# A change to a kernel

A Trainium2 kernel in Tile for eight cores. Each change is traced through the code before it is run; then its result is given, and at the end why.

## The inputs

From the reference program:

~~~python
D_MODEL = 1024
BATCH = 1
SEQ = 512
DEPTH = 1
CHUNK = 64
LEFT_CHUNKS = 8
BAND = LEFT_CHUNKS + 1
EPS = 1e-5
D_FF = 2816
SSD_HEADS = 16
SSD_HEAD_DIM = 64
SSD_INNER = SSD_HEADS * SSD_HEAD_DIM
SSD_GROUPS = 2
SSD_STATE = 128
CONV_WIDTH = 4
CONV_DIM = SSD_INNER + 2 * SSD_GROUPS * SSD_STATE
ATT_HEADS = 8
ATT_HEAD_DIM = 64
ATT_INNER = ATT_HEADS * ATT_HEAD_DIM
MAX_REL = 256
MIX_WIDTH = SSD_INNER + ATT_INNER
PROJ_DIM = SSD_INNER + CONV_DIM + SSD_HEADS + 3 * ATT_INNER
kernel_name = "hybrid_ssd_chunkattn_macaron_block"
_drawn_inputs = setup_float32
def setup_float32(seed: int = 0) -> dict:
    key = jax.random.key(0)
    ks = jax.random.split(key, 24)
    def nrm(k, shape, scale):
        return jax.random.normal(k, shape, jnp.float32) * scale
    def gain(k, n):
        return 1.0 + nrm(k, (DEPTH, n), 0.02)
    u = jax.random.uniform(ks[10], (DEPTH, SSD_HEADS), jnp.float32)
    dt0 = jnp.exp(u * (np.log(0.1) - np.log(0.001)) + np.log(0.001))
    dt_bias = dt0 + jnp.log(-jnp.expm1(-dt0))
    a_log = jnp.log(jax.random.uniform(ks[11], (DEPTH, SSD_HEADS), jnp.float32, 1.0, 16.0))
    return {
        "x": nrm(ks[0], (BATCH, SEQ, D_MODEL), 1.0),
        "ffn1_norm": gain(ks[1], D_MODEL),
        "ffn1_w_gate": nrm(ks[2], (DEPTH, D_MODEL, D_FF), D_MODEL ** -0.5),
        "ffn1_w_up": nrm(ks[3], (DEPTH, D_MODEL, D_FF), D_MODEL ** -0.5),
        "ffn1_w_down": nrm(ks[4], (DEPTH, D_FF, D_MODEL), D_FF ** -0.5),
        "mix_norm": gain(ks[5], D_MODEL),
        "w_in": nrm(ks[6], (DEPTH, D_MODEL, PROJ_DIM), D_MODEL ** -0.5),
        "conv_w": nrm(ks[7], (DEPTH, CONV_WIDTH, CONV_DIM), CONV_WIDTH ** -0.5),
        "conv_b": nrm(ks[8], (DEPTH, CONV_DIM), 0.02),
        "dt_bias": dt_bias,
        "a_log": a_log,
        "d_skip": 1.0 + nrm(ks[12], (DEPTH, SSD_HEADS), 0.1),
        "ssd_norm": gain(ks[13], SSD_INNER),
        "rel_bias": nrm(ks[14], (DEPTH, ATT_HEADS, 2 * MAX_REL + 1), 0.1),
        "w_out": nrm(ks[15], (DEPTH, MIX_WIDTH, D_MODEL), MIX_WIDTH ** -0.5),
        "ffn2_norm": gain(ks[16], D_MODEL),
        "ffn2_w_gate": nrm(ks[17], (DEPTH, D_MODEL, D_FF), D_MODEL ** -0.5),
        "ffn2_w_up": nrm(ks[18], (DEPTH, D_MODEL, D_FF), D_MODEL ** -0.5),
        "ffn2_w_down": nrm(ks[19], (DEPTH, D_FF, D_MODEL), D_FF ** -0.5),
        "final_norm": 1.0 + nrm(ks[20], (D_MODEL,), 0.02),
    }
def setup_float32(seed=0):
    import zlib
    import numpy as np
    out = dict(_drawn_inputs(seed))
    spreads = {}
    factors = {'ffn1_norm': 5.128,
     'mix_norm': 2.827,
     'conv_b': 13.781,
     'ssd_norm': 25.174,
     'rel_bias': 24.893,
     'ffn2_norm': 22.628,
     'final_norm': 25.744,
     'd_skip': 36.316}
    for name, (base, spread) in spreads.items():
        noise = np.random.default_rng([zlib.crc32(name.encode()), seed]).standard_normal(out[name].shape)
        drawn = base * np.exp(spread * noise) if base else spread * noise
        out[name] = __import__('jax').numpy.asarray(drawn.astype(out[name].dtype))
    for name, factor in factors.items():
        out[name] = (out[name] * factor).astype(out[name].dtype)
    return out
def setup_inputs():
    return {k: jnp.asarray(v).astype(jnp.bfloat16) for k, v in setup_float32(0).items()}
~~~

## The kernel

This version passes the check below. Parts that the changes do not touch are left out, as marked.

~~~python
from concourse import mybir, bass
BF = mybir.dt.bfloat16
F32 = mybir.dt.float32
ALU = mybir.AluOpType
ACT = mybir.ActivationFunctionType
AX = mybir.AxisListType
D = 1024
SEQ = 512
FF = 2816
FPC = FF // 8
MT = [(0, 128), (128, 128), (256, 96)]
PROJ = 4112
EPS = 1e-5
NEG = -1e30
ALL8 = [list(range(8))]
def input_shard_spec():
# ... lines 17 to 22 stand in the diff
    }
class K:
    def __init__(self, tc, ins, outs, groups):
        self.tc, self.nc, self.ins, self.out = tc, tc.nc, ins, outs[0]
        self.groups = groups
    def sb(self, shape, dt, name):
        return self.cp.tile(shape, dt, name=name)
    def masks(self):
# ... lines 31 to 36 left out
        self.identf = self.sb([128, 128], F32, "identf")
        g.memset(self.identf[:], 0.0)
        fill_where(self.identf[:], 128, 0, 1, -1, ALU.not_equal, 1.0)
        self.ident = self.sb([128, 128], BF, "ident")
# ... lines 41 to 43 left out
        fill_where(self.flip[:], 128, -127, 1, 1, ALU.not_equal, 1.0)
        self.tri = self.sb([128, 128], F32, "tri")
        g.memset(self.tri[:], 1.0)
# ... lines 47 to 53 stand in the diff
        fill_where(self.maskn[:], 128, 0, -1, 1, ALU.is_ge, NEG)
        self.mhalf = self.sb([128, 1], F32, "mhalf")
        g.memset(self.mhalf[:], -0.5)
        self.comb = {}
        for To in sorted({T // 8 for _, T in self.groups}):
# ... lines 59 to 64 left out
    def load_early(self):
        nc, ins = self.nc, self.ins
# ... lines 67 to 70 left out
        self.xown = []
        self.paced = []
        self.nrows = self.sb([32, 128], BF, "nrows")
        self.crows = self.sb([15, 128], BF, "crows")
        for gi, (t0, T) in enumerate(self.groups):
            To = T // 8
            C = 128 // To
            W = D // C
            xt = self.sb([128, W], BF, f"xown{gi}")
            for c in range(C):
                e, pid = ((sp, spid), (ac, apid))[c % 2]
                e.dma_start(out=xt[c * To : (c + 1) * To, :], in_=ins["x"][0, bass.ds(t0 + pid * To, To), c * W : (c + 1) * W])
            self.xown.append(xt)
# ... lines 84 to 91 stand in the diff
        ac, apid = nc.scalar, self.apid
        for i, n in enumerate(("ffn1_norm", "mix_norm", "ffn2_norm", "ssd_norm")):
            if i:
                ac.dma_start(out=self.nrows[8 * i : 8 * i + 8, :], in_=ins[n][0, :].rearrange("(k p) -> k p", p=128))
        rows = self.crows
# ... lines 97 to 100 left out
        self.hd = self.sb([128, 8], BF, "hd")
# ... lines 102 to 119 left out
        a = ext[0:1, 0:512]
        return bass.AP(a.tensor, a.offset, [[1, 128], [1, 512]])
# ... lines 122 to 131 stand in the diff
    def load_gu(self, f):
        for q in range(4):
            for j, n in enumerate(("gate", "up")):
                self.wdma(
# ... lines 136 to 146 stand in the diff
        self.wd[f] = ts
    def load_win(self):
        sp, p = self.nc.sync, self.spid
        w = self.ins["w_in"][0].rearrange("(k p) c -> p k c", p=128)
# ... lines 151 to 159 left out
        for n, parts, width in specs:
            t = self.sb([128, 8, width], BF, f"win_{n}")
            if n == "vd":
                self.nc.vector.memset(t[:, :, 0:64], 0.0)
            for o, off, cnt in parts:
                self.wdma(out=t[:, :, o : o + cnt], in_=w[:, :, bass.ds(off, cnt)])
            self.win[n] = t
# ... lines 167 to 173 stand in the diff
                in_=ins["w_out"][0, 256 * h : 256 * h + 256, :].rearrange("(r p) d -> p r d", p=128),
# ... lines 175 to 182 stand in the diff
        for gi, (t0, T) in enumerate(self.groups):
            To = T // 8
            C = 128 // To
            W = D // C
            t = self.sb([128, W], BF, f"fnw{gi}")
            for c in range(C):
                self.wdma(
                    out=t[c * To : (c + 1) * To, :],
                    in_=self.ins["final_norm"][c * W : (c + 1) * W].unsqueeze(0).to_broadcast([To, W]),
                )
            self.fnw.append(t)
    def prep0(self):
        nc = self.nc
        self.vec = self.sb([128, 47], F32, "vec")
        pv = self.ptp.tile([128, 1024], BF, name="tp")
        nc.tensor.transpose(pv[:, 0:8], self.nrows[0:8, :], self.ident[0:8, 0:8])
        nc.vector.tensor_copy(self.vec[:, 0:8], pv[:, 0:8])
    def prep(self):
        nc = self.nc
        for src, n, o in ((self.nrows[0:32, :], 24, 8), (self.crows[:], 15, 32)):
            n = src.shape[0]
            pv = self.ptp.tile([128, 1024], BF, name="tp")
            nc.tensor.transpose(pv[:, 0:n], src, self.ident[0:n, 0:n])
            lo = 8 if o == 8 else 0
# ... lines 207 to 219 stand in the diff
            nc.tensor.matmul(
                bb[:, (3 - d) * 128 : (4 - d) * 128],
# ... lines 222 to 226 left out
        self.bb = self.sb([128, 512], F32, "bb")
        nc.vector.tensor_copy(self.bb[:], bb[:])
        nc.vector.memset(self.bb[0:64, 448:512], NEG)
        self.pre = {}
        for n in "BCx":
            t = self.sb([128, 3 + SEQ], BF, f"pre_{n}")
            nc.gpsimd.memset(t[:, 0:3], 0.0)
            self.pre[n] = t
        self.tl = [self.sb([128, 4, 2, 32], BF, f"tl{i}") for i in range(2)]
        for t in self.tl:
# ... lines 237 to 245 stand in the diff
        self.cc.wait_inc(sem, inc, acquire=[dst[:]])
    def scatter(self, dst, src):
        sem = self.next_sem()
        inc = self.cc.remote_dma_broadcast_einops(dst[:], src[:], remote_sem=sem, rearrange="R p S f -> S p R f")
        self.cc.wait_inc(sem, inc, acquire=[dst[:]])
    def next_sem(self):
        s = self.cc.sems[self.semi]
        self.semi += 1
        return s
    def rstd_of(self, ms_psum, scale, tag):
        nc = self.nc
        ms = self.wp.tile([128, 1], F32, name=f"ms{tag}")
        nc.vector.tensor_scalar(ms[:], ms_psum, scale, EPS, ALU.mult, ALU.add)
        r = self.wp.tile([128, 1], F32, name=f"rstd{tag}")
        nc.gpsimd.tensor_tensor(r[:], ms[:], self.mhalf[:], ALU.pow)
# ... lines 261 to 291 stand in the diff
        self.gather(ha, hs)
        return ha
    def big(self, name):
        return self.shared[name]
    def ktiles(self, gi, ha):
        t0, T = self.groups[gi]
        To = T // 8
        C = 128 // To
        J = (D // C) // 128
        for j in range(J):
# ... lines 302 to 308 stand in the diff
        res = []
        for m, (o, n) in enumerate(MT):
            ps = []
            for which in range(2):
                p = self.pmm.tile([128, 512], F32, name="mm")
                kts = list(self.ktiles(gi, ha))
                for i, (kt, rhs) in enumerate(kts):
                    nc.tensor.matmul(
                        p[:n, :T],
                        lhsT=self.wgu[f][kt // 2][:, which, kt % 2, o : o + n],
                        rhs=rhs,
                        start=(i == 0),
# ... lines 321 to 334 stand in the diff
        To = T // 8
        C = 128 // To
        W = D // C
        acc = self.pacc.tile([128, 512], F32, name="acc")
        for m, (o, n) in enumerate(MT):
            for r in range(8):
                for c in range(C):
                    nc.tensor.matmul(
                        acc[c * To : (c + 1) * To, :W],
                        lhsT=grs[m][:, r, :],
                        rhs=self.wd[f][m][:, r, c * W : (c + 1) * W],
                        start=(m == 0 and r == 0),
                        stop=(m == 2 and r == 7),
                        skip_group_check=True,
                    )
# ... lines 350 to 356 stand in the diff
        nt = T // 128
        tt0 = t0 // 128
        cols = slice(t0, t0 + T)
        def proj(n, M):
            p = self.pmm.tile([128, 512], F32, name="mm")
# ... lines 362 to 499 stand in the diff
                pt[:, i * 128 : (i + 1) * 128], self.xT[:, t0 + i * 128 : t0 + (i + 1) * 128], self.ident[:]
            )
        nc.vector.tensor_tensor(
            self.xdt[:, tt0 : tt0 + nt].rearrange("p n (h d) -> p n h d", h=2),
# ... lines 504 to 508 left out
        for st in range(tt0 + nt):
            e, l0, N = Es[st, 0]
            pcb = self.pmm.tile([128, 512], F32, name="mm")
            nc.tensor.matmul(
                pcb[:, :N], lhsT=self.BT[:, st * 128 : (st + 1) * 128], rhs=self.CT[:, l0 : l0 + N], start=True, stop=True
# ... lines 514 to 525 stand in the diff
                _, l0, N = Es[st, h]
                nc.tensor.matmul(
                    py[h * 64 : (h + 1) * 64, l0 - t0 : l0 - t0 + N],
                    lhsT=self.xdt[:, st, h * 64 : (h + 1) * 64],
                    rhs=Ms[st, h][:],
                    start=(st == 0),
# ... lines 532 to 538 stand in the diff
        yr = self.big(f"yr{gi}")
        self.scatter(yr, yz)
        return yr, ar
    def mix_out(self, gi, yr, ar, xres):
        nc = self.nc
        t0, T = self.groups[gi]
        To = T // 8
        C = 128 // To
        W = D // C
        pa = self.pacc.tile([128, 512], F32, name="acc")
        for r in range(8):
# ... lines 550 to 564 stand in the diff
            for r in range(8):
# ... lines 566 to 583 stand in the diff
                    skip_group_check=True,
                )
        xo = self.xp.tile([128, W], F32, name=f"x2{gi}")
        nc.vector.scalar_tensor_tensor(xo[:], py[:, :W], rs[:, 0:1], xa[:], ALU.mult, ALU.add)
        return xo
    def finish(self, gi, x3):
        nc = self.nc
        t0, T = self.groups[gi]
        To = T // 8
        C = 128 // To
        W = D // C
        r = self.token_rstd(x3, To, W)
        fo = self.xp.tile([128, W], BF, name=f"fo{gi}")
        nc.vector.scalar_tensor_tensor(fo[:], x3[:], r[:, 0:1], self.fnw[gi][:], ALU.mult, ALU.mult)
        fa = self.big(f"ha{gi}")
        self.gather(fa, fo)
        o = self.out[0, t0 : t0 + T, :].rearrange("(r t) d -> t r d", t=To)
        for c in range(C):
            (nc.sync if c % 2 == 0 else nc.scalar).dma_start(
                out=o[:, :, c * W : (c + 1) * W], in_=fa[c * To : (c + 1) * To, :, :]
            )
    def run(self):
        tc, nc = self.tc, self.nc
        with (
            tc.sbuf_pool(name="const", bufs=1) as self.cp,
            tc.sbuf_pool(name="xchg", bufs=1) as self.xp,
            tc.sbuf_pool(name="work", bufs=2) as self.wp,
            tc.psum_pool(name="pmm", bufs=4) as self.pmm,
            tc.psum_pool(name="ptp", bufs=1) as self.ptp,
# ... lines 613 to 632 stand in the diff
                self.prep0()
# ... lines 634 to 640 stand in the diff
                self.CT = self.sb([128, SEQ], BF, "CT")
# ... lines 642 to 666 stand in the diff
~~~

## The check

Each version is built for the chip and then run in the instruction-level simulator with its race detector on. The run must end, and the outputs must be finite and agree with the reference within bounds. A version can fail by a data race, a semaphore race, a deadlock, NaN or inf, wrong values, a read of memory that it has not written, or a refusal by the build. The simulator fills memory that was never written with NaN and refuses most reads of bytes that still belong to an earlier tile. Tile gives a tile its slot at its first write; tiles of one tag take their slots in the order in which the code first writes them, while other ready work may be reordered; a deadlock over slots is found when the kernel is built.

## Change 1, to the kernel above

~~~diff
--- before.py
+++ after.py
@@ -17,6 +17,7 @@
     core = ("core_a", "core_b", "hbm")
     return {
         "ffn1_w_gate": (None, None, core),
+        "ffn1_w_down": (None, core, None),
         "ffn1_w_up": (None, None, core),
         "ffn2_w_gate": (None, None, core),
         "ffn2_w_up": (None, None, core),
@@ -47,7 +48,7 @@
         fill_where(self.tri[:], 128, 0, -1, 1, ALU.is_ge, 0.0)
         self.ones = self.sb([128, 128], F32, "ones")
         g.memset(self.ones[:], 1.0)
-        self.onesb = self.sb([128, 1], BF, "onesb")
+        self.onesb = self.sb([128, 128], BF, "onesb")
         g.memset(self.onesb[:], 1.0)
         self.maskn = self.sb([128, 128], BF, "maskn")
         g.memset(self.maskn[:], 0.0)
@@ -84,8 +85,8 @@
             if gi == 0:
                 ac.dma_start(out=self.nrows[0:8, :], in_=ins["ffn1_norm"][0, :].rearrange("(k p) -> k p", p=128))
         self.wgu = {}
-        for f in ("ffn1", "ffn2"):
-            self.wgu[f] = [self.sb([128, 2, 2, FPC], BF, f"{f}gu{q}") for q in range(4)]
+        self.wgu["ffn1"] = [self.sb([128, 2, 2, FPC], BF, f"gu{q}") for q in range(4)]
+        self.wgu["ffn2"] = self.wgu["ffn1"]
         self.load_gu("ffn1")
     def load_small(self):
         nc, ins = self.nc, self.ins
@@ -122,10 +123,10 @@
     def wdma(self, out, in_):
         d = self.nc.sync.dma_start(out=out, in_=in_)
         self.paced.append(d)
-        if len(self.paced) > 3:
+        if len(self.paced) > 2:
             self.tc.add_manual_dep(
                 d.ins,
-                self.paced[-4].ins.name,
+                self.paced[-3].ins.name,
                 mybir.DependencyInfo(mybir.DependencyClass.Sync, mybir.DependencyReason.DATA),
                 reason="pacing",
             )
@@ -136,11 +137,17 @@
                     out=self.wgu[f][q][:, j, :, :],
                     in_=self.ins[f"{f}_w_{n}"][0, q * 256 : (q + 1) * 256, :].rearrange("(k p) c -> p k c", p=128),
                 )
+    def load_down1(self):
+        self.wd1 = []
+        for m, (o, n) in enumerate(MT):
+            t = self.sb([n, D], BF, f"wd1{m}")
+            self.wdma(out=t[:], in_=self.ins["ffn1_w_down"][0, o : o + n, :])
+            self.wd1.append(t)
     def load_down(self, f):
         w = self.ins[f"{f}_w_down"][0].rearrange("(r f) d -> f r d", r=8)
         ts = []
         for m, (o, n) in enumerate(MT):
-            t = self.wd["ffn1"][m] if f == "ffn2" else self.sb([n, 8, D], BF, f"{f}d{m}")
+            t = self.sb([n, 8, D], BF, f"{f}d{m}")
             for h in range(4):
                 self.wdma(out=t[:, 2 * h : 2 * h + 2, :], in_=w[o : o + n, 2 * h : 2 * h + 2, :])
             ts.append(t)
@@ -167,7 +174,7 @@
     def load_late(self):
         sp, ins, nc = self.nc.sync, self.ins, self.nc
         self.wo = self.sb([128, 8, D], BF, "wo")
-        self.woa = self.sb([64, 8, D], BF, "woa")
+        self.woa = self.sb([128, 4, D], BF, "woa")
         for h in range(4):
             self.wdma(
                 out=self.wo[:, 2 * h : 2 * h + 2, :],
@@ -175,8 +182,8 @@
             )
         for h in range(2):
             self.wdma(
-                out=self.woa[:, 4 * h : 4 * h + 4, :],
-                in_=ins["w_out"][0, 1024 + 256 * h : 1280 + 256 * h, :].rearrange("(r p) d -> p r d", p=64),
+                out=self.woa[:, 2 * h : 2 * h + 2, :],
+                in_=ins["w_out"][0, 1024 + 256 * h : 1280 + 256 * h, :].rearrange("(r p) d -> p r d", p=128),
             )
     def load_final(self):
         self.fnw = []
@@ -207,13 +214,13 @@
             nc.vector.tensor_copy(self.vec[:, o : o + n - lo], pv[:, lo:n])
         self.cdiag = self.sb([128, 12, 128], BF, "cdiag")
         for i in range(12):
-            nc.gpsimd.tensor_scalar(self.cdiag[:, i, :], self.ident[:], self.vec[:, 32 + i : 33 + i], None, ALU.mult)
+            nc.vector.tensor_scalar(self.cdiag[:, i, :], self.ident[:], self.vec[:, 32 + i : 33 + i], None, ALU.mult)
         self.dsk = self.sb([128, 1], F32, "dsk")
         nc.vector.tensor_copy(self.dsk[:], self.hd[:, 4:5])
         self.dtb = self.sb([128, 2], F32, "dtb")
         nc.vector.tensor_copy(self.dtb[:], self.hd[:, 0:2])
         self.an = self.sb([128, 2], F32, "an")
-        nc.scalar.activation(self.an[:], self.hd[:, 2:4], ACT.Exp)
+        self.act(1, self.an[:], self.hd[:, 2:4], ACT.Exp)
         nc.vector.tensor_scalar(self.an[:], self.an[:], -1.0, None, ALU.mult)
         bb = self.pmm.tile([128, 512], F32, name="mm")
         for d in range(4):
@@ -237,9 +244,17 @@
             nc.gpsimd.memset(t[:], 0.0)
         nc.gpsimd.memset(self.tl[0][:, :, :, 3:6], 1.0)
         nc.gpsimd.memset(self.tl[1][:, :, :, 0:3], 1.0)
-    def prep_wo(self):
-        for r in range(8):
-            self.nc.vector.tensor_scalar(self.wo[:, r, :], self.wo[:, r, :], self.vec[:, 24 + r : 25 + r], None, ALU.mult)
+    def act(self, phase, *args, **kw):
+        d = self.nc.scalar.activation(*args, **kw)
+        self.phases.setdefault(phase, []).append(d)
+        for p in self.phases.get(phase - 1, []):
+            self.tc.add_manual_dep(
+                d.ins,
+                p.ins.name,
+                mybir.DependencyInfo(mybir.DependencyClass.NoSync, mybir.DependencyReason.DATA),
+                reason="table order",
+            )
+        return d
     def gather(self, dst, src):
         sem = self.next_sem()
         inc = self.cc.remote_dma_broadcast_einops(dst[:], src[:], remote_sem=sem, repeat="R p f -> S p R f")
@@ -261,31 +276,44 @@
         return r
     def token_rstd(self, xt, To, W):
         nc = self.nc
-        junk = self.xp.tile([128, W], BF, name="junk")
+        junk = self.wp.tile([128, W], BF, name="junk")
         ss = self.wp.tile([128, 1], F32, name="ss")
         nc.scalar.activation(junk[:], xt[:], ACT.Square, accum_out=ss[:])
         p = self.pacc.tile([128, 512], F32, name="sm")
         nc.tensor.matmul(p[:, 0:1], lhsT=self.comb[To][:], rhs=ss[:], start=True, stop=True)
         return self.rstd_of(p[:, 0:1], 1.0 / D, "t")
-    def norm_gather(self, gi, xt, vecofs, tag):
-        nc = self.nc
-        t0, T = self.groups[gi]
-        To = T // 8
-        C = 128 // To
-        W = D // C
-        J = W // 128
-        r = self.token_rstd(xt, To, W)
-        xn = self.xp.tile([128, W], BF, name="xn")
-        nc.vector.tensor_scalar(xn[:], xt[:], r[:, 0:1], None, ALU.mult)
+    def to_columns(self, gi, xt):
+        nc = self.nc
+        To = self.groups[gi][1] // 8
+        J = 8 * To // 128
         pt = self.ptp.tile([128, 1024], BF, name="tp")
         for j in range(J):
-            nc.tensor.transpose(pt[:, j * 128 : (j + 1) * 128], xn[:, j * 128 : (j + 1) * 128], self.ident[:])
-        hs = self.xp.tile([128, J * 128], BF, name=f"hs{tag}{gi}")
+            nc.tensor.transpose(pt[:, j * 128 : (j + 1) * 128], xt[:, j * 128 : (j + 1) * 128], self.ident[:])
+        xT = self.xp.tile([128, J * 128], BF, name=f"xT{gi}")
+        nc.vector.tensor_copy(xT[:], pt[:, 0 : J * 128])
+        return xT
+    def norm_gather(self, gi, xT, vecofs, tag):
+        nc = self.nc
+        To = self.groups[gi][1] // 8
+        C = 128 // To
+        J = 8 // C
+        sq = self.wp.tile([128, 8, To], BF, name="nsq")
+        nc.scalar.activation(sq[:].rearrange("p k t -> p (k t)"), xT[:], ACT.Square)
+        xw = self.wp.tile([128, J, C, To], BF, name="xw")
         w = self.vec[:, vecofs : vecofs + 8].rearrange("p (c j) -> p j c", c=C).unsqueeze(3).to_broadcast([128, J, C, To])
+        nc.vector.tensor_tensor(xw[:], xT[:].rearrange("p (j c t) -> p j c t", j=J, c=C), w, ALU.mult)
+        p = self.pacc.tile([128, 512], F32, name="sm")
+        for k in range(8):
+            nc.tensor.matmul(p[:, 0:To], lhsT=self.onesb[:], rhs=sq[:, k, :], start=(k == 0), stop=(k == 7))
+        ms = self.wp.tile([128, To], F32, name="nms")
+        nc.vector.tensor_scalar(ms[:], p[:, 0:To], 1.0 / D, EPS, ALU.mult, ALU.add)
+        r = self.wp.tile([128, To], F32, name="nrs")
+        nc.gpsimd.tensor_tensor(r[:], ms[:], self.mhalf[:].to_broadcast([128, To]), ALU.pow)
+        hs = self.xp.tile([128, J * 128], BF, name=f"hs{gi}")
         nc.vector.tensor_tensor(
-            hs[:].rearrange("p (j c t) -> p j c t", j=J, c=C),
-            pt[:, 0 : J * 128].rearrange("p (j c t) -> p j c t", j=J, c=C),
-            w,
+            hs[:].rearrange("p (k t) -> p k t", k=8),
+            xw[:].rearrange("p j c t -> p (j c) t"),
+            r[:].unsqueeze(1).to_broadcast([128, 8, To]),
             ALU.mult,
         )
         ha = self.big(f"ha{gi}")
@@ -302,7 +330,7 @@
             for c in range(C):
                 o = (j * C + c) * To
                 yield c * J + j, ha[:, :, o : o + To]
-    def ffn_up(self, gi, ha, f):
+    def ffn_up(self, gi, ha, f, phase):
         nc = self.nc
         t0, T = self.groups[gi]
         To = T // 8
@@ -321,14 +349,96 @@
                         stop=(i == 7),
                     )
                 ps.append(p)
-            s = self.wp.tile([128, 512], BF, name="silu")
-            nc.scalar.activation(s[:n, :T], ps[0][:n, :T], ACT.Silu)
+            s = self.wp.tile([128, T], BF, name="silu")
+            self.act(phase, s[:n, :T], ps[0][:n, :T], ACT.Silu)
             gt = self.xp.tile([n, 8, To], BF, name=f"gt{m}{gi}")
             nc.vector.tensor_tensor(gt[:].rearrange("p s t -> p (s t)"), s[:n, :T], ps[1][:n, :T], ALU.mult)
+            if f == "ffn1":
+                res.append(gt)
+                continue
             gr = self.big(f"gr{m}{gi}")
             self.scatter(gr, gt)
             res.append(gr)
         return res
+    def ffn1_down(self, gi, gts, xT):
+        nc = self.nc
+        T = self.groups[gi][1]
+        To = T // 8
+        C = 128 // To
+        J = 8 // C
+        order = [c * J + j for j in range(J) for c in range(C)]
+        pr = []
+        for half in range(2):
+            pt = self.xp.tile([128, 8, 4, To], BF, name=f"part{half}")
+            for pair in range(2):
+                ps = self.pmm.tile([128, 512], F32, name="mm")
+                for i in range(2):
+                    kt = order[4 * half + 2 * pair + i]
+                    for m, (o, n) in enumerate(MT):
+                        nc.tensor.matmul(
+                            ps[:, i * T : (i + 1) * T],
+                            lhsT=self.wd1[m][:, kt * 128 : (kt + 1) * 128],
+                            rhs=gts[m][:].rearrange("p s t -> p (s t)"),
+                            start=(m == 0),
+                            stop=(m == 2),
+                        )
+                dst = pt[:, :, 2 * pair : 2 * pair + 2, :].rearrange("p s k t -> p k s t")
+                src = ps[:, 0 : 2 * T].rearrange("p (k s t) -> p k s t", k=2, s=8)
+                if pair == 0:
+                    nc.vector.tensor_copy(dst, src)
+                else:
+                    nc.scalar.copy(dst, src)
+            r = self.big(f"pr{half}{gi}")
+            sem = self.next_sem()
+            inc = self.cc.remote_dma_broadcast_einops(
+                r[:],
+                pt[:].rearrange("p s k t -> p s (k t)"),
+                remote_sem=sem,
+                rearrange="R p S f -> S p R f",
+            )
+            self.cc.wait_inc(sem, inc, acquire=[r[:]])
+            pr.append(r)
+        x1 = self.xp.tile([128, 8 * To], F32, name=f"x1T{gi}")
+        sm = self.pacc.tile([128, 512], F32, name="sm")
+        for half in range(2):
+            cs = slice(half * 4 * To, (half + 1) * 4 * To)
+            for r in range(8):
+                nc.tensor.matmul(sm[:, cs], lhsT=self.ident[:], rhs=pr[half][:, r, :], start=(r == 0), stop=(r == 7))
+            nc.vector.scalar_tensor_tensor(x1[:, cs], sm[:, cs], 0.5, xT[:, cs], ALU.mult, ALU.add)
+        return x1
+    def to_rows(self, gi, x1T):
+        nc = self.nc
+        To = self.groups[gi][1] // 8
+        J = 8 * To // 128
+        p = self.pacc.tile([128, 512], F32, name="acc")
+        for j in range(J):
+            nc.tensor.transpose(p[:, j * 128 : (j + 1) * 128], x1T[:, j * 128 : (j + 1) * 128], self.identf[:])
+        xr = self.xp.tile([128, J * 128], F32, name=f"x1{gi}")
+        nc.scalar.copy(xr[:], p[:, : J * 128])
+        return xr
+    def rows_norm_gather(self, gi, x2, vecofs, tag):
+        nc = self.nc
+        To = self.groups[gi][1] // 8
+        C = 128 // To
+        W = D // C
+        J = W // 128
+        r = self.token_rstd(x2, To, W)
+        xn = self.wp.tile([128, W], BF, name="xn")
+        nc.vector.tensor_scalar(xn[:], x2[:], r[:, 0:1], None, ALU.mult)
+        pt = self.ptp.tile([128, 1024], BF, name="tp")
+        for j in range(J):
+            nc.tensor.transpose(pt[:, j * 128 : (j + 1) * 128], xn[:, j * 128 : (j + 1) * 128], self.ident[:])
+        hs = self.xp.tile([128, J * 128], BF, name=f"hs{gi}")
+        w = self.vec[:, vecofs : vecofs + 8].rearrange("p (c j) -> p j c", c=C).unsqueeze(3).to_broadcast([128, J, C, To])
+        nc.vector.tensor_tensor(
+            hs[:].rearrange("p (j c t) -> p j c t", j=J, c=C),
+            pt[:, 0 : J * 128].rearrange("p (j c t) -> p j c t", j=J, c=C),
+            w,
+            ALU.mult,
+        )
+        ha = self.big(f"ha{gi}")
+        self.gather(ha, hs)
+        return ha
     def ffn_down(self, gi, grs, f, xres, out_name):
         nc = self.nc
         t0, T = self.groups[gi]
@@ -350,7 +460,7 @@
         xo = self.xp.tile([128, W], F32, name=f"{out_name}{gi}")
         nc.vector.scalar_tensor_tensor(xo[:], acc[:, :W], 0.5, xres[:], ALU.mult, ALU.add)
         return xo
-    def mixer(self, gi, ha):
+    def mixer(self, gi, ha, exp_phase, silu_phase):
         nc = self.nc
         t0, T = self.groups[gi]
         To = T // 8
@@ -362,138 +472,154 @@
             for i, (kt, rhs) in enumerate(self.ktiles(gi, ha)):
                 nc.tensor.matmul(p[:M, :T], lhsT=self.win[n][:, kt, :M], rhs=rhs, start=(i == 0), stop=(i == 7))
             return p
-        p = proj("vd", 128)
-        dtr = self.xp.tile([2, 512], F32, name="dtr")
-        nc.vector.tensor_copy(dtr[:, :T], p[0:2, :T])
-        vT = self.xp.tile([128, 512], BF, name="vT")
-        nc.scalar.copy(vT[64:128, :T], p[64:128, :T])
-        ps = self.pacc.tile([128, 512], F32, name="sm")
-        for i in range(nt):
-            nc.tensor.transpose(ps[:, 2 * i : 2 * i + 2], dtr[:, i * 128 : (i + 1) * 128], self.identf[0:2, 0:2])
-        sh = [128, nt, 2]
-        v3 = lambda t: t[:].rearrange("p (n h) -> p n h", h=2)[:, 0:nt, :]
-        new = lambda n: self.wp.tile([128, 8], F32, name=n)
-        bc = lambda t: t[:].unsqueeze(1).to_broadcast(sh)
-        u, ab, ex, ln, mx = new("dt_u"), new("dt_ab"), new("dt_ex"), new("dt_ln"), new("dt_mx")
-        nc.vector.tensor_tensor(v3(u), ps[:, 0 : 2 * nt].rearrange("p (n h) -> p n h", h=2), bc(self.dtb), ALU.add)
-        nc.vector.scalar_tensor_tensor(ab[:, : 2 * nt], u[:, : 2 * nt], -1.0, u[:, : 2 * nt], ALU.mult, ALU.max)
-        nc.scalar.activation(ex[:, : 2 * nt], ab[:, : 2 * nt], ACT.Exp, scale=-1.0)
-        nc.scalar.activation(ln[:, : 2 * nt], ex[:, : 2 * nt], ACT.Ln, bias=1.0)
-        nc.vector.tensor_scalar(mx[:, : 2 * nt], u[:, : 2 * nt], 0.0, None, ALU.max)
         dt = self.dt[:, tt0 : tt0 + nt, :]
         da = self.da[:, tt0 : tt0 + nt, :]
-        nc.vector.tensor_tensor(dt, v3(mx), v3(ln), ALU.add)
-        nc.vector.tensor_tensor(da, dt, bc(self.an), ALU.mult)
-        pc = self.pacc.tile([128, 512], F32, name="sm")
-        for i in range(nt):
-            for j in range(tt0 + i + 1):
-                nc.tensor.matmul(
-                    pc[:, 2 * i : 2 * i + 2],
-                    lhsT=(self.tri if j == tt0 + i else self.ones)[:],
-                    rhs=self.da[:, j, :],
-                    start=(j == 0),
-                    stop=(j == tt0 + i),
-                )
-        acs = new("acs")
-        nc.vector.tensor_copy(acs[:, : 2 * nt], pc[:, : 2 * nt])
-        rem = acs
-        tlA, tlB = (t[:, tt0 : tt0 + nt] for t in self.tl)
-        for k in range(3):
-            nc.vector.tensor_copy(tlA[:, :, :, k], v3(rem))
-            nc.vector.tensor_scalar(tlB[:, :, :, 3 + k], tlA[:, :, :, k], -1.0, None, ALU.mult)
-            if k < 2:
-                r2 = new(f"acs_r{k}")
-                nc.vector.tensor_tensor(v3(r2), v3(rem), tlA[:, :, :, k], ALU.subtract)
-                rem = r2
-        for ab_i in range(2):
+        Es = {}
+        def exps():
+            p = proj("vd", 128)
+            dtr = self.wp.tile([2, T], F32, name="dtr")
+            nc.vector.tensor_copy(dtr[:, :T], p[0:2, :T])
+            vT = self.wp.tile([128, T], BF, name="vT")
+            nc.scalar.copy(vT[64:128, :T], p[64:128, :T])
+            ps = self.pacc.tile([128, 512], F32, name="sm")
+            for i in range(nt):
+                nc.tensor.transpose(ps[:, 2 * i : 2 * i + 2], dtr[:, i * 128 : (i + 1) * 128], self.identf[0:2, 0:2])
+            sh = [128, nt, 2]
+            v3 = lambda t: t[:].rearrange("p (n h) -> p n h", h=2)[:, 0:nt, :]
+            new = lambda n: self.wp.tile([128, 8], F32, name=n)
+            bc = lambda t: t[:].unsqueeze(1).to_broadcast(sh)
+            u, ab, ex, ln, mx = new("dt_u"), new("dt_ab"), new("dt_ex"), new("dt_ln"), new("dt_mx")
+            nc.vector.tensor_tensor(v3(u), ps[:, 0 : 2 * nt].rearrange("p (n h) -> p n h", h=2), bc(self.dtb), ALU.add)
+            nc.vector.scalar_tensor_tensor(ab[:, : 2 * nt], u[:, : 2 * nt], -1.0, u[:, : 2 * nt], ALU.mult, ALU.max)
+            self.act(exp_phase, ex[:, : 2 * nt], ab[:, : 2 * nt], ACT.Exp, scale=-1.0)
+            self.act(exp_phase, ln[:, : 2 * nt], ex[:, : 2 * nt], ACT.Ln, bias=1.0)
+            nc.vector.tensor_scalar(mx[:, : 2 * nt], u[:, : 2 * nt], 0.0, None, ALU.max)
+            nc.vector.tensor_tensor(dt, v3(mx), v3(ln), ALU.add)
+            nc.vector.tensor_tensor(da, dt, bc(self.an), ALU.mult)
+            pc = self.pacc.tile([128, 512], F32, name="sm")
+            for i in range(nt):
+                for j in range(tt0 + i + 1):
+                    nc.tensor.matmul(
+                        pc[:, 2 * i : 2 * i + 2],
+                        lhsT=(self.tri if j == tt0 + i else self.ones)[:],
+                        rhs=self.da[:, j, :],
+                        start=(j == 0),
+                        stop=(j == tt0 + i),
+                    )
+            acs = new("acs")
+            nc.vector.tensor_copy(acs[:, : 2 * nt], pc[:, : 2 * nt])
+            rem = acs
+            tlA, tlB = (t[:, tt0 : tt0 + nt] for t in self.tl)
+            for k in range(3):
+                nc.vector.tensor_copy(tlA[:, :, :, k], v3(rem))
+                nc.vector.tensor_scalar(tlB[:, :, :, 3 + k], tlA[:, :, :, k], -1.0, None, ALU.mult)
+                if k < 2:
+                    r2 = new(f"acs_r{k}")
+                    nc.vector.tensor_tensor(v3(r2), v3(rem), tlA[:, :, :, k], ALU.subtract)
+                    rem = r2
+            for ab_i in range(2):
+                pt = self.ptp.tile([128, 1024], BF, name="tp")
+                for i in range(nt):
+                    nc.tensor.transpose(
+                        pt[0:64, i * 128 : (i + 1) * 128],
+                        self.tl[ab_i][:, tt0 + i].rearrange("p h k -> p (h k)"),
+                        self.ident[:],
+                    )
+                nc.vector.tensor_copy(self.tr[ab_i][:, cols], pt[0:64, :T])
             pt = self.ptp.tile([128, 1024], BF, name="tp")
             for i in range(nt):
                 nc.tensor.transpose(
-                    pt[0:64, i * 128 : (i + 1) * 128],
-                    self.tl[ab_i][:, tt0 + i].rearrange("p h k -> p (h k)"),
-                    self.ident[:],
+                    pt[:, i * 64 : (i + 1) * 64], vT[64:128, i * 128 : (i + 1) * 128], self.ident[64:128, 64:128]
                 )
-            nc.vector.tensor_copy(self.tr[ab_i][:, cols], pt[0:64, :T])
-        pt = self.ptp.tile([128, 1024], BF, name="tp")
-        for i in range(nt):
-            nc.tensor.transpose(
-                pt[:, i * 64 : (i + 1) * 64], vT[64:128, i * 128 : (i + 1) * 128], self.ident[64:128, 64:128]
-            )
-        nc.scalar.copy(self.v[:, tt0 : tt0 + nt, :], pt[:, : nt * 64].rearrange("p (n d) -> p n d", d=64))
-        p = proj("qk", 128)
-        nc.scalar.mul(self.qT[:, cols], p[0:64, :T], 0.125)
-        nc.vector.tensor_copy(self.kT[:, cols], p[64:128, :T])
-        Es = {}
-        for st in range(tt0 + nt):
-            l0 = max(t0, st * 128)
-            N = t0 + T - l0
-            for h in range(2):
-                pe = self.pmm.tile([128, 512], F32, name="mm")
-                diag = l0 == st * 128
-                rows = slice(h * 32, h * 32 + 6)
-                lhsT = self.tr[1][rows, st * 128 : (st + 1) * 128]
-                nd = 128 if diag else 0
-                if diag:
-                    nc.tensor.matmul(pe[:, :128], lhsT=lhsT, rhs=self.tr[0][rows, l0 : l0 + 128], start=True, stop=False)
-                    nc.tensor.matmul(pe[:, :128], lhsT=self.ident[:], rhs=self.maskn[:], start=False, stop=True)
-                if N > nd:
+            nc.vector.tensor_copy(
+                self.v[:, tt0 : tt0 + nt],
+                pt[:, : nt * 64].rearrange("p (n d) -> p n d", d=64).unsqueeze(2).to_broadcast([128, nt, 2, 64]),
+            )
+            p = proj("qk", 128)
+            nc.scalar.mul(self.qT[:, cols], p[0:64, :T], 0.125)
+            nc.vector.tensor_copy(self.kT[:, cols], p[64:128, :T])
+            for st in range(tt0 + nt):
+                l0 = max(t0, st * 128)
+                N = t0 + T - l0
+                for h in range(2):
+                    pe = self.pmm.tile([128, 512], F32, name="mm")
+                    diag = l0 == st * 128
+                    rows = slice(h * 32, h * 32 + 6)
+                    lhsT = self.tr[1][rows, st * 128 : (st + 1) * 128]
+                    nd = 128 if diag else 0
+                    if diag:
+                        nc.tensor.matmul(pe[:, :128], lhsT=lhsT, rhs=self.tr[0][rows, l0 : l0 + 128], start=True, stop=False)
+                        nc.tensor.matmul(pe[:, :128], lhsT=self.ident[:], rhs=self.maskn[:], start=False, stop=True)
+                    if N > nd:
+                        nc.tensor.matmul(
+                            pe[:, nd:N], lhsT=lhsT, rhs=self.tr[0][rows, l0 + nd : l0 + N], start=True, stop=True
+                        )
+                    e = self.wp.tile([128, N], BF, name=f"E{st}{h}")
+                    self.act(exp_phase, e[:], pe[:, :N], ACT.Exp)
+                    Es[st, h] = (e, l0, N)
+            po = self.pacc.tile([128, 512], F32, name="acc")
+            for i in range(nt):
+                qt = tt0 + i
+                N = (qt + 1) * 128
+                sc = self.pmm.tile([128, 512], F32, name="mm")
+                nc.tensor.matmul(sc[:, :N], lhsT=self.qT[:, qt * 128 : (qt + 1) * 128], rhs=self.kT[:, 0:N], start=True, stop=True)
+                s = self.wp.tile([128, 512], F32, name="att_s")
+                mx = self.wp.tile([128, 1], F32, name="att_mx")
+                nc.vector.tensor_tensor(s[:, :N], sc[:, :N], self.bb[:, 512 - N : 512], ALU.add)
+                nc.vector.tensor_reduce(mx[:], s[:, :N], axis=AX.X, op=ALU.max, negate=True)
+                pr = self.wp.tile([128, 512], BF, name="att_p")
+                sm = self.wp.tile([128, 1], F32, name="att_sum")
+                self.act(exp_phase, pr[:, :N], s[:, :N], ACT.Exp, bias=mx[:, 0:1], accum_out=sm[:])
+                rc = self.wp.tile([128, 1], F32, name="att_rc")
+                nc.vector.reciprocal(rc[:], sm[:])
+                pn = self.wp.tile([128, 512], BF, name="att_pn")
+                nc.vector.tensor_scalar(pn[:, :N], pr[:, :N], rc[:, 0:1], None, ALU.mult)
+                pt = self.ptp.tile([128, 1024], BF, name="tp")
+                for k in range(qt + 1):
+                    nc.tensor.transpose(pt[:, k * 128 : (k + 1) * 128], pn[:, k * 128 : (k + 1) * 128], self.ident[:])
+                pT = self.wp.tile([128, 512], BF, name="att_pT")
+                nc.vector.tensor_copy(pT[:, :N], pt[:, :N])
+                for k in range(qt + 1):
                     nc.tensor.matmul(
-                        pe[:, nd:N], lhsT=lhsT, rhs=self.tr[0][rows, l0 + nd : l0 + N], start=True, stop=True
+                        po[:, i * 128 : (i + 1) * 128],
+                        lhsT=self.v[:, k].rearrange("p e d -> p (e d)"),
+                        rhs=pT[:, k * 128 : (k + 1) * 128],
+                        start=(k == 0),
+                        stop=(k == qt),
                     )
-                e = self.xp.tile([128, N], BF, name=f"E{st}{h}")
-                nc.scalar.activation(e[:], pe[:, :N], ACT.Exp)
-                Es[st, h] = (e, l0, N)
-        po = self.pacc.tile([128, 512], F32, name="acc")
-        for i in range(nt):
-            qt = tt0 + i
-            N = (qt + 1) * 128
-            sc = self.pmm.tile([128, 512], F32, name="mm")
-            nc.tensor.matmul(sc[:, :N], lhsT=self.qT[:, qt * 128 : (qt + 1) * 128], rhs=self.kT[:, 0:N], start=True, stop=True)
-            s = self.wp.tile([128, 512], F32, name="att_s")
-            mx = self.wp.tile([128, 1], F32, name="att_mx")
-            nc.vector.tensor_tensor(s[:, :N], sc[:, :N], self.bb[:, 512 - N : 512], ALU.add)
-            nc.vector.tensor_reduce(mx[:], s[:, :N], axis=AX.X, op=ALU.max, negate=True)
-            pr = self.wp.tile([128, 512], BF, name="att_p")
-            sm = self.wp.tile([128, 1], F32, name="att_sum")
-            nc.scalar.activation(pr[:, :N], s[:, :N], ACT.Exp, bias=mx[:, 0:1], accum_out=sm[:])
-            rc = self.wp.tile([128, 1], F32, name="att_rc")
-            nc.vector.reciprocal(rc[:], sm[:])
-            pn = self.wp.tile([128, 512], BF, name="att_pn")
-            nc.vector.tensor_scalar(pn[:, :N], pr[:, :N], rc[:, 0:1], None, ALU.mult)
-            pt = self.ptp.tile([128, 1024], BF, name="tp")
-            for k in range(qt + 1):
-                nc.tensor.transpose(pt[:, k * 128 : (k + 1) * 128], pn[:, k * 128 : (k + 1) * 128], self.ident[:])
-            pT = self.wp.tile([128, 512], BF, name="att_pT")
-            nc.vector.tensor_copy(pT[:, :N], pt[:, :N])
-            for k in range(qt + 1):
-                nc.tensor.matmul(
-                    po[0:64, i * 128 : (i + 1) * 128],
-                    lhsT=self.v[:, k, :],
-                    rhs=pT[:, k * 128 : (k + 1) * 128],
-                    start=(k == 0),
-                    stop=(k == qt),
-                )
-        at = self.xp.tile([64, 8, To], BF, name=f"at{gi}")
-        nc.vector.tensor_copy(at[:].rearrange("p s t -> p (s t)"), po[0:64, :T])
-        ar = self.big(f"ar{gi}")
-        self.scatter(ar, at)
-        def conv(n, ci, dst):
-            pre = self.pre[n]
-            p = proj(n, 128)
-            nc.vector.tensor_copy(pre[:, 3 + t0 : 3 + t0 + T], p[:, :T])
-            q = self.pmm.tile([128, 512], F32, name="mm")
-            for k in range(4):
-                nc.tensor.matmul(
-                    q[:, :T],
-                    lhsT=self.cdiag[:, 4 * ci + k, :],
-                    rhs=pre[:, t0 + k : t0 + k + T],
-                    start=(k == 0),
-                    stop=(k == 3),
-                )
-            nc.scalar.activation(dst[:, cols], q[:, :T], ACT.Silu, bias=self.vec[:, 44 + ci : 45 + ci])
-        conv("B", 1, self.BT)
-        conv("C", 2, self.CT)
-        conv("x", 0, self.xT)
+            at = self.xp.tile([128, 8, To], BF, name=f"at{gi}")
+            nc.vector.tensor_copy(at[:].rearrange("p s t -> p (s t)"), po[:, :T])
+            ar = self.big(f"ar{gi}")
+            self.scatter(ar, at)
+            return ar
+        def silus():
+            def conv(n, ci, dst):
+                pre = self.pre[n]
+                p = proj(n, 128)
+                nc.vector.tensor_copy(pre[:, 3 + t0 : 3 + t0 + T], p[:, :T])
+                q = self.pmm.tile([128, 512], F32, name="mm")
+                for k in range(4):
+                    nc.tensor.matmul(
+                        q[:, :T],
+                        lhsT=self.cdiag[:, 4 * ci + k, :],
+                        rhs=pre[:, t0 + k : t0 + k + T],
+                        start=(k == 0),
+                        stop=(k == 3),
+                    )
+                self.act(silu_phase, dst[:, cols], q[:, :T], ACT.Silu, bias=self.vec[:, 44 + ci : 45 + ci])
+            conv("B", 1, self.BT)
+            conv("C", 2, self.CT)
+            conv("x", 0, self.xT)
+            pz = proj("z", 128)
+            zs = self.wp.tile([128, T], BF, name="zs")
+            self.act(silu_phase, zs[:, :T], pz[:, :T], ACT.Silu)
+            return zs
+        if silu_phase < exp_phase:
+            zs = silus()
+            ar = exps()
+        else:
+            ar = exps()
+            zs = silus()
         pt = self.ptp.tile([128, 1024], BF, name="tp")
         for i in range(nt):
             nc.tensor.transpose(
@@ -514,12 +640,9 @@
             )
             for h in range(2):
                 e, l0, N = Es[st, h]
-                m = self.xp.tile([128, N], BF, name=f"M{st}{h}")
+                m = self.wp.tile([128, N], BF, name=f"M{st}{h}")
                 nc.vector.tensor_tensor(m[:], e[:], pcb[:, :N], ALU.mult)
                 Ms[st, h] = m
-        pz = proj("z", 128)
-        zs = self.xp.tile([128, 512], BF, name="zs")
-        nc.scalar.activation(zs[:, :T], pz[:, :T], ACT.Silu)
         py = self.pacc.tile([128, 512], F32, name="acc")
         for st in range(tt0 + nt):
             for h in range(2):
@@ -532,7 +655,7 @@
                     stop=True,
                     skip_group_check=True,
                 )
-        y = self.xp.tile([128, 512], BF, name="y")
+        y = self.wp.tile([128, T], BF, name="y")
         nc.vector.scalar_tensor_tensor(y[:, :T], self.xT[:, cols], self.dsk[:, 0:1], py[:, :T], ALU.mult, ALU.add)
         yz = self.xp.tile([128, 8, To], BF, name=f"yz{gi}")
         nc.vector.tensor_tensor(yz[:].rearrange("p s t -> p (s t)"), y[:, :T], zs[:, :T], ALU.mult)
@@ -550,15 +673,15 @@
             for c in range(C):
                 nc.tensor.matmul(
                     pa[c * To : (c + 1) * To, :W],
-                    lhsT=ar[:, r, :],
-                    rhs=self.woa[:, r, c * W : (c + 1) * W],
+                    lhsT=ar[r % 2 * 64 : r % 2 * 64 + 64, r, :],
+                    rhs=self.woa[r % 2 * 64 : r % 2 * 64 + 64, r // 2, c * W : (c + 1) * W],
                     start=(r == 0),
                     stop=(r == 7),
                     skip_group_check=True,
                 )
-        xa = self.xp.tile([128, W], F32, name="xa")
+        xa = self.wp.tile([128, W], F32, name="xa")
         nc.vector.tensor_tensor(xa[:], pa[:, :W], xres[:], ALU.add)
-        sq = self.xp.tile([128, 8, To], BF, name="sq")
+        sq = self.wp.tile([128, 8, To], BF, name="sq")
         nc.vector.tensor_tensor(sq[:], yr[:], yr[:], ALU.mult)
         ss = self.pacc.tile([128, 512], F32, name="sm")
         for c in range(C):
@@ -566,18 +689,22 @@
                 nc.tensor.matmul(
                     ss[c * To : (c + 1) * To, 0:1],
                     lhsT=sq[:, r, :],
-                    rhs=self.onesb[:],
+                    rhs=self.onesb[:, 0:1],
                     start=(r == 0),
                     stop=(r == 7),
                     skip_group_check=True,
                 )
         rs = self.rstd_of(ss[:, 0:1], 1.0 / 1024, "y")
+        yw = self.wp.tile([128, 8, To], BF, name="yw")
+        nc.vector.tensor_tensor(
+            yw[:], yr[:], self.vec[:, 24:32].unsqueeze(2).to_broadcast([128, 8, To]), ALU.mult
+        )
         py = self.pacc.tile([128, 512], F32, name="acc")
         for r in range(8):
             for c in range(C):
                 nc.tensor.matmul(
                     py[c * To : (c + 1) * To, :W],
-                    lhsT=yr[:, r, :],
+                    lhsT=yw[:, r, :],
                     rhs=self.wo[:, r, c * W : (c + 1) * W],
                     start=(r == 0),
                     stop=(r == 7),
@@ -613,20 +740,23 @@
             tc.psum_pool(name="pacc", bufs=1) as self.pacc,
         ):
             self.wd = {}
+            self.phases = {}
             self.shared = {}
             for gi, (t0, T) in enumerate(self.groups):
                 To = T // 8
                 W = D * To // 128
                 self.shared[f"ha{gi}"] = self.xp.tile([128, 8, W], BF, name=f"ha{gi}")
+                for h in range(2):
+                    self.shared[f"pr{h}{gi}"] = self.xp.tile([128, 8, 4 * To], BF, name=f"pr{h}{gi}")
                 for m, (o, n) in enumerate(MT):
                     self.shared[f"gr{m}{gi}"] = self.xp.tile([n, 8, To], BF, name=f"gr{m}{gi}")
-                self.shared[f"ar{gi}"] = self.xp.tile([64, 8, To], BF, name=f"ar{gi}")
+                self.shared[f"ar{gi}"] = self.xp.tile([128, 8, To], BF, name=f"ar{gi}")
                 self.shared[f"yr{gi}"] = self.xp.tile([128, 8, To], BF, name=f"yr{gi}")
             self.semi = 0
             with tc.collective(
                 replica_groups=ALL8,
                 shared_outs=[t[:] for t in self.shared.values()],
-                sems=12 * len(self.groups),
+                sems=16 * len(self.groups),
             ) as self.cc:
                 self.load_early()
                 self.masks()
@@ -634,7 +764,7 @@
                 self.dt = self.sb([128, 4, 2], F32, "dt")
                 self.da = self.sb([128, 4, 2], F32, "da")
                 self.tr = [self.sb([64, SEQ], BF, f"tr{i}") for i in range(2)]
-                self.v = self.sb([128, 4, 64], BF, "v")
+                self.v = self.sb([128, 4, 2, 64], BF, "v")
                 self.qT = self.sb([64, SEQ], BF, "qT")
                 self.kT = self.sb([64, SEQ], BF, "kT")
                 self.BT = self.sb([128, SEQ], BF, "BT")
@@ -642,25 +772,32 @@
                 self.xT = self.sb([128, SEQ], BF, "xT")
                 self.xdt = self.sb([128, 4, 128], BF, "xdt")
                 G = range(len(self.groups))
-                hs = [self.norm_gather(gi, self.xown[gi], 0, "a") for gi in G]
+                xT = [self.to_columns(gi, self.xown[gi]) for gi in G]
+                hs = [self.norm_gather(gi, xT[gi], 0, "a") for gi in G]
                 self.load_small()
-                self.load_down("ffn1")
+                self.load_down1()
                 self.load_win()
                 self.load_late()
+                self.load_down("ffn2")
+                self.load_final()
+                x1T = [None] * len(G)
+                for gi in G:
+                    gr = self.ffn_up(gi, hs[gi], "ffn1", 0)
+                    if gi == 0:
+                        self.prep()
+                    x1T[gi] = self.ffn1_down(gi, gr, xT[gi])
+                    hs[gi] = self.norm_gather(gi, x1T[gi], 8, "b")
                 self.load_gu("ffn2")
-                self.load_final()
-                gr = [self.ffn_up(gi, hs[gi], "ffn1") for gi in G]
-                self.prep()
-                self.prep_wo()
-                x1 = [self.ffn_down(gi, gr[gi], "ffn1", self.xown[gi], "x1") for gi in G]
-                self.load_down("ffn2")
-                hs = [self.norm_gather(gi, x1[gi], 8, "b") for gi in G]
-                yas = [self.mixer(gi, hs[gi]) for gi in G]
-                x2 = [self.mix_out(gi, *yas[gi], x1[gi]) for gi in G]
-                hs = [self.norm_gather(gi, x2[gi], 16, "c") for gi in G]
-                gr = [self.ffn_up(gi, hs[gi], "ffn2") for gi in G]
-                x3 = [self.ffn_down(gi, gr[gi], "ffn2", x2[gi], "x3") for gi in G]
+                x2 = [None] * len(G)
+                x1 = [None] * len(G)
                 for gi in G:
-                    self.finish(gi, x3[gi])
+                    x1[gi] = self.to_rows(gi, x1T[gi])
+                    yr, ar = self.mixer(gi, hs[gi], 1, 2 * gi)
+                    x2[gi] = self.mix_out(gi, yr, ar, x1[gi])
+                    hs[gi] = self.rows_norm_gather(gi, x2[gi], 16, "c")
+                gr = [self.ffn_up(gi, hs[gi], "ffn2", 2) for gi in G]
+                for gi in G:
+                    x3 = self.ffn_down(gi, gr[gi], "ffn2", x2[gi], "x3")
+                    self.finish(gi, x3)
 def kernel(tc, ins, outs):
     K(tc, ins, outs, [(0, 256), (256, 256)]).run()
~~~

### Trace

1. Hunks in order.
- `ffn1_w_down` is sharded on axis 1, giving 352 rows per core.
- `onesb` grows to [128,128].
- `wgu["ffn2"]` aliases `wgu["ffn1"]`.
- Pacing distance drops from 4 to 3.
- `load_down1` adds `wd1`; `load_down` always allocates.
- `woa` goes from [64,8,D] to [128,4,D].
- `cdiag` moves to VectorE; `an` goes through `act`, which adds NoSync edges from phase p-1.
- `prep_wo` is replaced by `yw`.
- `to_columns`, a column-wise `norm_gather`, `ffn1_down`, `to_rows` and `rows_norm_gather` are added; tag `hs{gi}` is shared by three gathers.
- `mixer` is split into `exps` and `silus`; `v` becomes [128,4,2,64]; `at` and `ar` become 128 partitions.
- `mix_out` reads `ar` and `woa` at partition 0 or 64.
- `pr{h}{gi}` buffers are added; `sems` becomes 16 per group; `run` is reordered.

2. Shard and `wd1`. Slices `o : o + n` are 0:128, 128:256 and 256:352 of 352 rows, so they stay in range. Tiles are [128,1024], [128,1024] and [96,1024], matching `gts[m]` with n rows each. The local contraction is over this core's 352 FF rows.

3. Does `ffn1_down` keep the column order? To=32, C=4, W=256, J=2. `order` is [0,2,4,6,1,3,5,7]. `to_columns` puts block j at columns 128j, with (c,t) inside, for feature tile c*2+j. Index 4*half+2*pair+i therefore equals j*4+c with j=half. First: half 0, pair 0, i 0 is kt 0, columns 0:32. Middle: half 0, pair 1, i 1 is kt 6, columns 96:128. Last: half 1, pair 1, i 1 is kt 7, columns 224:256. `cs` is 0:128 then 128:256, so `xT[:, cs]` pairs with the same features.

4. PSUM there: `ps[:, i * T : (i + 1) * T]` uses 0:256 then 256:512 fp32, exactly 2 KiB. The i=0 group ends at m=2 before the i=1 group starts, so the second `first_mm` clears bits nobody still needs. In `sm`, half 0's eight matmuls finish before half 1 starts, and the VectorE read of the same tile is ordered by Tile's bank tracking.

5. Exchange: `"R p S f -> S p R f"` takes `pt` as [128,8,128] into `pr` as [128,8,128]. Summing over r with `ident` adds the eight cores' partials, then `0.5` and `xT` give the residual. Semaphores used per group: gather a, two `pr`, gather b, `ar`, `yr`, gather c, three `gr`, final gather: 11. Two groups need 22 of 32.

6. `norm_gather`: eight K=128 matmuls with `onesb` give the token sum on all 128 partitions. `ms` reads PSUM on VectorE; GpSimd `pow` reads only SBUF `ms` and `mhalf`. `xw` columns are (j c t), the order of `hs`. `vec[:, 0:8]` comes from `prep0`; `vec[:, 8:16]` comes from `prep()`, called at gi=0 before the first `norm_gather(..., 8, "b")`. Writers precede readers.

7. Can `act` edges form a cycle? Phase 0 in `ffn_up` has no predecessor phase. `an` (phase 1) points back at three recorded Silus. `mixer(0)` has silu phase 0 and exp phase 1, and `silu_phase < exp_phase` issues silus first. `mixer(1)` has exp 1, silu 2, exps first. Final `ffn_up` is phase 2. Each edge aims at an instruction already recorded, hence backwards in code order. Slot order agrees: `acc` goes `to_rows`, `po`, `py`, then `mix_out`'s two, each drained before the next.

8. Shared weights: `load_gu("ffn2")` stands after both ffn1 `ffn_up` calls, so the overwrite waits for those readers as ordinary write-after-read. `wdma` pacing names an earlier DMA. `load_down("ffn2")` fills `wd` before `ffn_down`.

9. Space: `wgu` loses 11264 bytes and `woa` 8192; `wd1` adds 6144, `E` and `M` second slots about 7168. Net change is small. PSUM tags are unchanged: four `mm`, one `tp`, `acc`, `sm`.

10. `v` and `po`: `lhsT=self.v[:, k]...` is [128,128], duplicating the head's 64 rows on partitions 64:128. `at` copies all 128. `woa` row 1024+128q+p sits at partition p, slot q; head r has q=r//2 and p from (r%2)*64. Arithmetic for `mix_out` is correct.

11. Is `mix_out` legal on TensorE? The lines are
`lhsT=ar[r % 2 * 64 : r % 2 * 64 + 64, r, :]` and `pa[c * To : (c + 1) * To, :W]`.
Both operands start on the same partition, so the tile position is well formed. For r=0, K=64 uses array rows 0-63; for r=1, rows 64-127; the last, r=7, uses 64-127 again. Column tiles are c*32. All 32 matmuls write one tile `pa`, one bank, columns 0:256.

12. What orders r=0 against r=1? At r=0, c=3 (rows 0-63, quadrant 3) is followed by r=1, c=0 (rows 64-127, quadrant 0) in the same bank; one c-loop later the same quadrant is written from the other row tile. The instructions share an engine, and `start`/`stop` only set flags. No semaphore or other engine's instruction stands between them. The Trainium skill's PSUM page says different row tiles cannot access one bank at the same time and that software must synchronise them; two such writes into one bank and quadrant raised a collision or gave wrong sums. Its TensorE page says matmuls on distinct row groups run concurrently, starting about 4 ns apart, while W=256 columns stream for some 107 ns even warm. In-order completion does not prevent that overlap. Tile gives two TensorE instructions queue order only, which does not cover row tiles.

13. Does earlier code have the same pattern? Previously `ar[:, r, :]` was 64 partitions from 0: one row tile. In the `E` matmuls, heads at rows 0 and 32 each have their own `pe`, and the full-height `ident` matmul overlaps either row group. The `vT` transposes all start at row 64. The new alternation in `pa` is therefore the one printed place where disjoint row tiles share a bank.

14. Remaining: `yw` reads `vec[:, 24:32]`, written by `prep()`; `wo` is no longer scaled, so the norm weight is applied once. `to_rows` transposes F32 with `identf` into F32 PSUM. No other fault appears.

15. Forecast: layouts, phases, slots and semaphores close. The unordered row-tile writes into `pa` occur on every schedule, in `mix_out` for gi=0 first, so a PSUM bank conflict is expected. The doubt is whether the simulator's detector models concurrent row tiles; without that, the arithmetic would agree.

Verdict before the run: it fails with a data race (chance of passing: 40 in 100).

### Result

The version failed with a data race.

~~~text
concourse.bass_interp.WorkerRaceCondition: Worker process crashed during simulation: 1 (exit code 1), 2 (exit code 1), 3 (exit code 1), 4 (exit code 1), 5 (exit code 1), 6 (exit code 1), 7 (exit code 1), 8 (exit code 1)
Worker 1 raised bass_rust.PsumBankConflict: PSUM bank conflict (core 0): PE WRITE(acc_920) and the earlier PE WRITE(acc_920) both use PSUM bank 6, partitions 0-31, and nothing orders them: the earlier instruction is PE instruction #663 and engine PE is only synchronized with PE instructions through #649. PSUM collision: two Tensor Engine matmuls from different row tiles (stationary operands at SBUF partitions 0 and 64, tiling mode 64x32) write the same PSUM bank quadrant (partitions 0-31 and 0-31) without ordering. The PE array runs different row tiles of one tiling mode concurrently; on trn2  [cut]
Prior Instruction I-921 :  PE Matmult wait:S[DVE_88]>=93 out=[dt.float32@acc_920_set:[[512, 32], [1, 256]]] in=[dt.bfloat16@woa_321_set:[[4096, 64], [1, 256]], dt.bfloat16@ar0_118_set:[[256, 64], [1, 32]]] start_tensor_calc=True stop_tensor_calc=False tile_size=(64, 32) tile_position=(0, 0) ldweights=False  layer=timed_kernel
Current Instruction I-925 :  PE Matmult out=[dt.float32@acc_920_set:[[512, 32], [1, 256]]] in=[dt.bfloat16@woa_321_set+262144:[[4096, 64], [1, 256]], dt.bfloat16@ar0_118_set+16416:[[256, 64], [1, 32]]] start_tensor_calc=False stop_tensor_calc=False tile_size=(64, 32) tile_position=(64, 0) ldweights=False  layer=timed_kernel
Prior Instruction Traceback:
File "kernel.py", line 803, in kernel
K(tc, ins, outs, [(0, 256), (256, 256)]).run()
File "kernel.py", line 796, in run
x2[gi] = self.mix_out(gi, yr, ar, x1[gi])
File "kernel.py", line 674, in mix_out
nc.tensor.matmul(
~~~

## Trying a fix

Step 12 found it: I-921, tile_position (0, 0), is r=0; I-925, (64, 0), is r=1; both write acc_920, bank 6, partitions 0-31. The message is cut after "on trn2". A repair needs one PSUM tile per row half; `mm` has slots, and the `woa` packing stays.

~~~diff
--- before.py
+++ after.py
@@ -669,17 +669,18 @@
         C = 128 // To
         W = D // C
-        pa = self.pacc.tile([128, 512], F32, name="acc")
+        pa = [self.pacc.tile([128, 512], F32, name="acc"), self.pmm.tile([128, 512], F32, name="mm")]
         for r in range(8):
             for c in range(C):
                 nc.tensor.matmul(
-                    pa[c * To : (c + 1) * To, :W],
+                    pa[r % 2][c * To : (c + 1) * To, :W],
                     lhsT=ar[r % 2 * 64 : r % 2 * 64 + 64, r, :],
                     rhs=self.woa[r % 2 * 64 : r % 2 * 64 + 64, r // 2, c * W : (c + 1) * W],
-                    start=(r == 0),
-                    stop=(r == 7),
+                    start=(r < 2),
+                    stop=(r > 5),
                     skip_group_check=True,
                 )
         xa = self.wp.tile([128, W], F32, name="xa")
-        nc.vector.tensor_tensor(xa[:], pa[:, :W], xres[:], ALU.add)
+        nc.vector.tensor_tensor(xa[:], pa[0][:, :W], xres[:], ALU.add)
+        nc.vector.tensor_tensor(xa[:], xa[:], pa[1][:, :W], ALU.add)
         sq = self.wp.tile([128, 8, To], BF, name="sq")
         nc.vector.tensor_tensor(sq[:], yr[:], yr[:], ALU.mult)
~~~

Even heads now write only `acc` and odd heads only an `mm` bank, so no bank meets both row tiles. Each of the two groups starts at its own first head and ends at its last; each VectorE add has one PSUM input. The bank total stays seven. The extra `mm` tile is drained before `py` is needed, so a slot deadlock is unlikely. The larger risk is a fault after `mix_out` that the crash hid, such as reuse of `hs{gi}`. Chance of passing: 82 in 100.

The patched version passed the check.

The run confirms that splitting even and odd heads over two PSUM tiles ends the conflict; the patched version was not run on a chip. The patch cures the fault and keeps the packed `woa`. It gives up one `mm` slot during `mix_out` and adds a VectorE add. "drained before `py` is needed" is not assured: `py` takes the `acc` slot, which the first add frees, and does not wait for the `mm` tile. "A repair needs one PSUM tile per row half" is too strict: the two row halves may share a bank where software orders their writes. The feared reuse of `hs{gi}` raised nothing.

## Why change 1 failed

Different row tiles of one tiling mode may not write one PSUM bank quadrant at the same time, and software must order them; the message and the Trainium skill's PSUM page both give this rule. The old `ar[:, r, :]` was 64 partitions from 0, a single row tile, which protected the passing kernel.

A chip would be harmed: the skill page records error 1004 for such writes at four or more fp32 columns per matmul.

The trace in hindsight. The forecast before the first run was right. Steps 11-12 decided it, and step 13 gave the protection in the old code.

Step 1's "Pacing distance drops from 4 to 3" is off by one: `d` is appended before the lookup, so `self.paced[-4]` is three DMAs back and `self.paced[-3]` is two. Step 9's "Net change is small" is not supported: its list omits the four new `pr` buffers (8192 bytes per partition) and the two `part` tiles (4096), and it gave no byte total for the whole pool.

The result settles the doubt in step 15: the detector does model concurrent row tiles. The patched version passed, so the check found no second fault behind the first.

To carry over. When a change puts the K operands of matmuls on different partition ranges, check whether matmuls with nothing but queue order between them become different row tiles of one tiling mode writing the same PSUM bank quadrant, in one accumulation or in two; queue order on TensorE does not separate them.
